# A change to a kernel

A Trainium2 kernel in raw Bass. Each change is traced through the code before it is run; then its result is given, and at the end why.

## The inputs

From the reference program:

~~~python
D_MODEL = 1024
BATCH = 1
SEQ = 512
DEPTH = 2
POOL_WIDTH = D_MODEL // 4
FOURIER_WIDTH = D_MODEL // 4
ATTN_WIDTH = D_MODEL // 2
POOL_WINDOWS = (2, 4, 8, 16)
N_POOL_GROUPS = len(POOL_WINDOWS)
POOL_GROUP_DIM = POOL_WIDTH // N_POOL_GROUPS
N_FOURIER_GROUPS = 4
FOURIER_GROUP_DIM = FOURIER_WIDTH // N_FOURIER_GROUPS
ATTN_HEADS = 4
ATTN_HEAD_DIM = ATTN_WIDTH // (2 * ATTN_HEADS)
ATTN_V_DIM = 2 * ATTN_HEAD_DIM
Q_BLOCK = 128
D_FF = 2816
IN_COLS = POOL_WIDTH + FOURIER_WIDTH + 3 * ATTN_WIDTH
NORM_EPS = 1e-6
HEAD_DIM = 64
N_HEADS_MOBA = 6
N_HEADS_DIL = 6
N_HEADS_MEM = 4
D_MOBA = N_HEADS_MOBA * HEAD_DIM
D_DIL = N_HEADS_DIL * HEAD_DIM
D_MEM = N_HEADS_MEM * HEAD_DIM
D_MIX = D_MOBA + D_DIL + D_MEM
D_IN = 4 * D_MOBA + 4 * D_DIL + 2 * D_MEM
N_MEM = 256
MOBA_BLOCK = 256
MOBA_TOPK = 3
MOBA_Q_CHUNK = 32
DIL_PATTERNS = ((128, 1), (512, 4), (2048, 16))
ROPE_THETA = 10000.0
EPS = 1e-6
_drawn_inputs = setup_inputs
def setup_inputs(seed=0):
    out = dict(first_inputs(seed))
    for name, value in second_inputs(seed + 1).items():
        if name != "x":
            out[name + "_2"] = value
    return out
def setup_inputs(seed=0):
    import zlib
    import numpy as np
    out = dict(_drawn_inputs(seed))
    spreads = {}
    factors = {'mem_2': 2.718, 'norm_g_2': 8.0, 'mem_norm_g_2': 8.0, 'qk_g_2': 8.0}
    for name, (base, spread) in spreads.items():
        noise = np.random.default_rng([zlib.crc32(name.encode()), seed]).standard_normal(out[name].shape)
        drawn = base * np.exp(spread * noise) if base else spread * noise
        out[name] = __import__('jax').numpy.asarray(drawn.astype(out[name].dtype))
    for name, factor in factors.items():
        out[name] = (out[name] * factor).astype(out[name].dtype)
    return out
~~~

## The kernel

This version passes the check below. Parts that the changes do not touch are left out, as marked.

~~~python
from contextlib import ExitStack
import math
import numpy as np
import concourse.bass as bass
from concourse import mybir
F32 = mybir.dt.float32
F32R = mybir.dt.float32r
ALU = mybir.AluOpType
ACT = mybir.ActivationFunctionType
AX_X = mybir.AxisListType.X
P = 128
D = 1024
T = 512
KB = D // P
TB = T // P
# ... lines 16 to 18 left out
PANEL = 2048
# ... lines 20 to 25 left out
MIX_PANELS = 12
# ... lines 27 to 35 left out
SUM_BANK = 4
HEADS1 = 4
UNITS1 = HEADS1 * TB
SLOPES = [2.0 ** (-8.0 * (i + 1) / HEADS1) for i in range(HEADS1)]
PAD = 8
# ... lines 41 to 45 left out
NC = 4 * P + 1
MIX_ORDER = (
    [("a", c, 0) for c in range(2)]
    + [("f", c, 1 if c else None) for c in range(2)]
# ... lines 50 to 64 stand in the diff
MEM_UNITS = 2 * TB
GROUP_PAIRS = GROUPS - 2
UNITS2 = MEM_UNITS + GROUP_PAIRS * TB
class Stage:
    def __init__(self, l, gi, branch):
        self.l, self.gi, self.branch = l, gi, branch
        self.memory = branch is None
# ... lines 72 to 94 left out
    before = None
# ... lines 96 to 100 left out
        before = here
# ... lines 102 to 141 left out
def build(nc, x, mem, stream, vecs1, vecs2, final_g, lamv, consts, dist, masks, recip, rope, out):
    ctx = ExitStack()
    with ctx:
        def sb(name, shape, dt=F32, stack=ctx):
            return stack.enter_context(nc.sbuf_tensor(name, shape, dt))
        def sem(name):
            return ctx.enter_context(nc.semaphore(name))
# ... lines 149 to 152 left out
        w_hi = sb("w_hi", [P, 2, PANEL], F32R)
        w_lo = sb("w_lo", [P, 2, PANEL], F32R)
# ... lines 155 to 168 left out
        hraw = sb("hraw", [P, 2, T])
# ... lines 170 to 173 left out
        tok_rstd = sb("tok_rstd", [P, TB])
        tick = sb("tick", [P, 1])
# ... lines 176 to 178 left out
        ffn = ExitStack()
        hid_hi = sb("hid_hi", [P, FB, T], F32R, ffn)
        hid_lo = sb("hid_lo", [P, FB, T], F32R, ffn)
        ffn.close()
        first = ExitStack()
        sb("first_hid", [P, FB * T + 14 * T], F32, first)
        mem_sb = sb("mem_sb", [P, TB, T], F32, first)
# ... lines 186 to 213 stand in the diff
        vp_hi = sb("vp_hi", [P, TB, 2, P], F32R, two)
        vp_lo = sb("vp_lo", [P, TB, 2, P], F32R, two)
        rope_sb = sb("rope_sb", [P, 2, T], F32, two)
# ... lines 217 to 237 left out
        ps = ctx.enter_context(nc.psum_tensor("ps", [P, 8, 512], F32))
# ... lines 239 to 245 left out
        panel_done = sem("panel_done")
# ... lines 247 to 254 left out
        rstd_turned = sem("rstd_turned")
# ... lines 256 to 261 left out
        unit_in = sem("unit_in")
# ... lines 263 to 268 left out
        unit_ready = sem("unit_ready")
        unit_hi = sem("unit_hi")
        unit_lo = sem("unit_lo")
        pooled = sem("pooled")
        bias_ready = sem("bias_ready")
        s_scores = sem("s_scores")
        s_max = sem("s_max")
        s_exp = sem("s_exp")
# ... lines 277 to 283 stand in the diff
        s_oguess = sem("s_oguess")
        s_y = sem("s_y")
        mem_sq = sem("mem_sq")
# ... lines 287 to 312 left out
        units1 = [(h, b) for h in range(HEADS1) for b in range(TB)]
        @block.sync
        def _(sp):
# ... lines 316 to 323 left out
            def turn(l, gi, j):
# ... lines 325 to 328 left out
                for i in range(4):
                    o, n = 32 * i, 32 * (i ^ 1)
                    sp.dma_start(hraw[o:o + 32, 1, :], xs[n:n + 32, j, :]).then_inc(turned, 16)
# ... lines 332 to 343 left out
        def _(gp):
            with gp.Fori(0, (ALL_PANELS + SPARE_PANELS) // 2) as i:
                for s in range(2):
                    for part in range(LO_PARTS):
# ... lines 348 to 350 left out
                        ins = gp.tensor_tensor(w_lo[:, s, c], raw[:, s, c], w_hi[:, s, c].bitcast(F32), ALU.subtract)
                    ins.then_inc(lo_split, 1)
        @block.tensor
        def _(pe):
            def three(dst, l_hi, l_lo, r_hi, r_lo, first, last):
                pe.matmul(dst, l_hi, r_hi, start=first, stop=False)
                pe.matmul(dst, l_hi, r_lo, start=False, stop=False)
                return pe.matmul(dst, l_lo, r_hi, start=False, stop=last)
            def panel(p):
                pe.wait_ge(lo_split, p + 1)
# ... lines 361 to 412 left out
            def project_out(p0, odd, ready, order=range(KB), begun=(0, 0, 0, 0)):
                for j in range(OUT_PANELS):
                    panel(p0 + j)
                    for g in range(2):
                        for i in range(begun[j], KB):
                            if j == 0 and g == 0:
                                ready(i)
                            mm = project(j, g, (odd + j) % 2, order[i], i)
                        if g == 0:
                            mm.then_inc(out_ready, 1)
                    mm.then_inc(panel_done, 1)
            def project(j, g, s, k, i):
                w = [t[:, s, :].rearrange("p (k g n) -> p k g n", k=KB, g=2) for t in (w_hi, w_lo)]
                return three(ps[:, DONE_ORDER[2 * j + g], :], w[0][:, k, g, :], w[1][:, k, g, :],
                             h_hi[:, k, :], h_lo[:, k, :], i == 0, i == KB - 1)
            def mixer1(l, n, p0):
                lo0 = NU * l
                def finish(i, mm):
                    mm.then_inc(unit_ready if MIX_UNITS[i][3] is None else panel_done, 1)
                def free_bank(i):
                    pe.wait_ge(unit_lo, lo0 + i - 3)
# ... lines 434 to 450 left out
                mm.then_inc(rstd_turned, 1)
# ... lines 452 to 454 left out
                for t in range(TB):
                    free_bank(i)
                    s = slice(P * t, P * t + P)
                    for c in range(2):
                        mm = three(ps[:, MIX_UNITS[i][2], 256 * c:256 * c + 256], f_hi[:, c, s], f_lo[:, c, s],
                                   w_hi[:, 1, 0:256], w_lo[:, 1, 0:256], True, True)
                    finish(i, mm)
# ... lines 462 to 483 stand in the diff
                            free_bank(i + t)
                        s = slice(P * t, P * t + P)
                        for k in range(KB // 2):
                            kk = KB // 2 * j + k
                            mm = three(ps[:, MIX_UNITS[i + t][2], :], h_hi[:, kk, s], h_lo[:, kk, s],
                                       w[0][:, k, :], w[1][:, k, :], kk == 0, kk == KB - 1)
                        if j == 1:
# ... lines 491 to 545 stand in the diff
                        pe.wait_ge(s_osq, HEADS1 * l + h + 1)
                        if h:
# ... lines 548 to 555 stand in the diff
                if c % 2 == 0:
                    panel(p + c // 2)
                w = chunk_slices(c // 2)
                for k in range(KB):
                    mm = three(ps[:, c, 0:width], w[0][:, k, c % 2, :], w[1][:, k, c % 2, :],
                               act_hi[:, k, :], act_lo[:, k, :], k == 0, k == KB - 1)
                mm.then_inc(panel_done if c % 2 else chunk_ready, 1)
# ... lines 563 to 592 left out
            def attention_step(here, before, s, produce):
                unit = lagged(here, before, s, 0)
                if unit:
# ... lines 596 to 598 left out
                    if u and stage.memory:
                        pe.wait_ge(t_exp, stage.u0 + u)
                    elif not stage.memory:
                        pe.wait_ge(t_exp if u == 0 and before.memory else t_max, stage.u0 + u)
                    scores(stage, u).then_inc(t_scores, 1)
                unit = lagged(here, before, s, LAG_OUT)
                if unit and ends_group(unit[1]):
                    stage, u = unit
                    pe.wait_ge(t_tlo, stage.u0 + u + 1)
# ... lines 608 to 613 left out
                if unit:
                    stage, u = unit
                    pe.wait_ge(t_att, stage.u0 + u + 1)
                    if not stage.memory:
                        pe.wait_ge(t_tlo, stage.u0 + u)
                    elif u >= 2:
                        pe.wait_ge(t_tlo, stage.u0 + u - 1)
                    for h in range(2):
                        for kb in range(stage.widths[u] // P):
                            if stage.memory:
                                n = 256 * h + P * kb
                                dst, src = ps[:, 2 + u % 2, n:n + P], att2[:, h, 256 * (u % 2) + P * kb:256 * (u % 2) + P * kb + P]
                            else:
                                dst, src = ps[:, 2 + h, P * kb:P * kb + P], att2[:, h, P * kb:P * kb + P]
# ... lines 628 to 746 left out
        def _(act):
# ... lines 748 to 752 left out
            def split_after(p, s):
                act.wait_ge(panel_done, p + 1)
                split(p + 2, s)
# ... lines 756 to 768 left out
            def gained(n, gain, last_panel=None, odd=0, h_used=False):
# ... lines 770 to 777 left out
                if h_used:
# ... lines 779 to 781 left out
                    act.wait_ge(panel_done, last_panel + 1)
# ... lines 783 to 811 left out
            def feed_forward(F, p0, odd, before_two=False):
                def two_silu(i):
                    for e in range(2):
                        split_after(p0 + 2 * i + e, (odd + e) % 2)
                        act.wait_ge(gate_in, FB * F + 2 * i + e + 1)
                        act.activation(hraw[:, e, :], hraw[:, e, :], ACT.Silu).then_inc(silu_ready, 1)
# ... lines 818 to 831 left out
                for d in range(DOWN_PANELS - 1):
                    split_after(pd + d, (odd + d) % 2)
                    if before_two and d == 7:
                        load_memory()
                        act.dma_start(mask[:].rearrange("p a n -> p (a n)"), masks).then_inc(in_two, 16)
                        act.dma_start(rope_sb[:].rearrange("p a n -> p (a n)"), rope).then_inc(in_two, 16)
# ... lines 838 to 850 stand in the diff
                        act.wait_ge(unit_ready, READY1 * l + READY_BEFORE[i + 1])
                    else:
                        act.wait_ge(panel_done, p0 + ends + 1)
                    src, scale = hraw[:, i % 2, :] if kind in NORMED else ps[:, bank, :], 1.0
                    if kind == "a":
# ... lines 856 to 867 stand in the diff
                        dst = h_hi[:, 2 + c, :]
# ... lines 869 to 876 stand in the diff
                    act.activation(bias[:, h % 2, :], dist_sb[:], ACT.Copy, scale=-SLOPES[h]).then_inc(bias_ready, 1)
# ... lines 878 to 884 stand in the diff
                        act.wait_ge(s_o, 2 * (HEADS1 * l + h + 1))
                        act.activation(sq[:, 0, :], ps[:, 6 + h % 2, :], ACT.Square).then_inc(s_osq, 1)
                    if s >= 7 and (s - 7) % TB == TB - 1 and s - 7 < UNITS1:
                        h = (s - 7) // TB
                        act.wait_ge(s_osum, HEADS1 * l + h + 1)
                        guesses(ps[:, 7 - h % 2, :], T, s_oguess)
                    if s < UNITS1:
                        act.wait_ge(s_max, u0 + s + 1)
                        for j in range(2):
                            ins = act.activation(prob1[:, s % 2, j, :], prob1[:, s % 2, j, :], ACT.Exp,
                                                 bias=nmx[:, s % 2, j:j + 1], accum_out=ssum[:, s % 2, j:j + 1])
                        ins.then_inc(s_exp, 1)
                        if s % TB == 0 and s // TB + 1 < HEADS1:
                            head_bias(s // TB + 1)
                    if 3 <= s <= UNITS1 + 2:
                        u = s - 3
                        h, b = units1[u]
# ... lines 902 to 910 stand in the diff
                w = slice(0, width)
                g = v2_all[:, bass.ds(gain, 1)]
                act.activation(xs[:, j, w], ps[:, bank, w], ACT.Copy, scale=g)
                act.activation(sq[:, j, w], ps[:, bank, w], ACT.Square).then_inc(hn_in, 1)
            def mean_square(i, j, bank, width):
                w = slice(0, width)
                act.wait_ge(hn_mm, i + 1)
                act.activation(ms[:, j, w], ps[:, bank, w], ACT.Identity, bias=eps).then_inc(hn_ms, 1)
# ... lines 919 to 925 left out
            def key_out(l, gi):
                p = BASE2 + LAYER2_PANELS * l + 2 * gi
                act.wait_ge(panel_done, p + 1)
# ... lines 929 to 932 left out
            def second_split(l, gi):
                p = BASE2 + LAYER2_PANELS * l + 2 * gi + 1
                act.wait_ge(panel_done, p + 1)
                split(p + 2, 1)
            def attention_step(here, before, s, produce):
# ... lines 938 to 941 left out
                if unit:
                    stage, u = unit
                    b, kbs = u % TB, stage.widths[u] // P
                    act.wait_ge(t_tr, stage.u0 + u + 1)
                    if b == 0 and (u or not stage.memory):
                        act.wait_ge(t_o, stage.outs0 + u // TB)
                    if stage.memory:
                        src = ps[:, 2 + u % 2, :].rearrange("p (h k n) -> p h k n", h=2, k=2)
                    else:
                        src = ps[:, 2:4, 0:P * kbs].rearrange("p h (k n) -> p h k n", k=kbs)
                    act.activation(pt_hi[:, :, 0:kbs, P * b:P * b + P], src, ACT.Copy).then_inc(t_thi, 1)
                unit = lagged(here, before, s, LAG_ATT)
                if unit and not unit[0].memory:
# ... lines 955 to 957 left out
                    act.wait_ge(t_tr, stage.u0 + u)
                    for h in range(2):
                        ins = act.activation(att2[:, h, w], prob2[:, h, w], ACT.Copy, scale=rsum[:, u % 2, h:h + 1])
                    ins.then_inc(t_att, 1)
                unit = lagged(here, before, s, 0)
                if unit:
                    stage, u = unit
                    act.wait_ge(t_max, stage.u0 + u + 1)
                    for h in range(2):
                        if stage.memory:
                            w, src = slice(256 * (u % 2), 256 * (u % 2) + 256), ps[:, h, 0:256]
                        else:
                            w = slice(0, stage.widths[u])
                            src = prob2[:, h, w]
                        ins = act.activation(prob2[:, h, w], src, ACT.Exp, bias=nmx[:, u % 2, h:h + 1],
                                             accum_out=ssum[:, u % 2, h:h + 1])
                    ins.then_inc(t_exp, 1)
# ... lines 975 to 978 left out
                if here and not here.memory and s == 4:
                    act.wait_ge(v_tr, 7 * here.l + here.gi)
                    for h in range(2):
                        c = slice(64 * h, 64 * h + 64)
                        ins = act.activation(vp_hi[:, :, h, c], ps[:, 5, :].rearrange("p (t n) -> p t n", t=TB)[:, :, c],
# ... lines 984 to 1071 left out
        def _(dve):
# ... lines 1073 to 1080 left out
            def remainder(dst, src, hi):
                return dve.tensor_tensor(dst, src, hi.bitcast(F32), ALU.subtract)
# ... lines 1083 to 1127 left out
            def feed_forward(n, F, p0, o0, next_n, next_gain):
                dve.wait_ge(guess_ready, n + 1)
                newton(T)
                def two_gated(i):
                    for e in range(2):
# ... lines 1133 to 1142 left out
                        remainder(hid_lo[:, c, :], sq[:, e:e + 1, :], hid_hi[:, c, :]).then_inc(hid_ready, 1)
# ... lines 1144 to 1173 left out
            def project_out(p0, o0, next_n=None, next_gain=None):
                update(lambda i: (panel_done, p0 + i // 2 + 1) if i % 2 else (out_ready, o0 + i // 2 + 1),
                       1.0, next_n, next_gain, KB)
            def pool_block(l, c):
                n = T + 2 * PAD
                up = slice(64, P)
                a = apad[:, c, :]
                w0, w1 = win[:, 0, :], win[:, 1, :]
                dve.tensor_tensor(w0[:, 1:n], a[:, 0:n - 1], a[:, 1:n], ALU.add)
                dve.drain()
                if c == 0:
                    dve.tensor_tensor(w1[up, 2:n - 1], w0[up, 1:n - 2], w0[up, 3:n], ALU.add)
                else:
                    dve.tensor_tensor(w1[:, 2:n - 1], w0[:, 1:n - 2], w0[:, 3:n], ALU.add)
                    dve.drain()
                    dve.tensor_tensor(w0[:, 4:n - 3], w1[:, 2:n - 5], w1[:, 6:n - 1], ALU.add)
                    dve.drain()
                    dve.tensor_tensor(w1[up, 8:n - 7], w0[up, 4:n - 11], w0[up, 12:n - 3], ALU.add)
                dve.drain()
                t = slice(PAD, PAD + T)
                if c == 0:
                    dve.wait_ge(in_mix, 32 * l + 32)
                for rows, w in ((slice(0, 64), w0), (up, w1)):
                    dve.tensor_tensor(hraw[rows, c, :], w[rows, t], rec_sb[rows, c, :], ALU.mult)
                dve.drain()
                dve.tensor_tensor(hraw[:, c, :], hraw[:, c, :], a[:, t], ALU.subtract)
                dve.drain()
                dve.tensor_copy(m_hi[:, c, :], hraw[:, c, :])
                dve.drain()
                remainder(m_lo[:, c, :], hraw[:, c, :], m_hi[:, c, :]).then_inc(pooled, 1)
            def mixer1(l, n, p0):
                dve.wait_ge(guess_ready, n + 1)
                newton(T)
                dve.engine_nop().then_inc(rstd_ready, 1)
# ... lines 1208 to 1247 stand in the diff
                        ins = remainder(h_lo[:, 2 + c, :], src, h_hi[:, 2 + c, :])
                    else:
                        ins = dve.scalar_tensor_tensor(out=h_lo[:, c, :], in0=src,
# ... lines 1251 to 1256 stand in the diff
                        h, b = units1[s]
                        dve.wait_ge(s_scores, u0 + s + 1)
                        if b == 0:
                            dve.wait_ge(bias_ready, HEADS1 * l + h + 1)
                        if s >= 2:
                            dve.wait_ge(s_att, u0 + s - 1)
                        dve.memset(tick[:], 0.0)
                        for j in range(2):
                            dve.tensor_tensor_reduce(prob1[:, s % 2, j, :], ps[:, 2 * (s % 2) + j, :],
                                                     bias[:, h % 2, T - P - P * b:2 * T - P - P * b],
                                                     1.0, -3e38, ALU.add, ALU.max, mx[:, s % 2, j:j + 1])
                        dve.drain()
                        dve.tensor_scalar(nmx[:, s % 2, :], mx[:, s % 2, :], -1.0, None, ALU.mult).then_inc(s_max, 1)
                    if 1 <= s <= UNITS1:
                        u = s - 1
                        dve.wait_ge(s_exp, u0 + u + 1)
                        if u >= 2:
                            dve.wait_ge(s_tr, u0 + u - 1)
                        dve.reciprocal(rsum[:, u % 2, :], ssum[:, u % 2, :])
                        dve.drain()
                        dve.tensor_scalar(att1[:, u % 2, :], prob1[:, u % 2, 0, :], rsum[:, u % 2, 0:1], None, ALU.mult)
                        dve.tensor_tensor(rsum[:, u % 2, 1:2], rsum[:, u % 2, 1:2], nlam_all[:, l:l + 1], ALU.mult)
                        dve.drain()
# ... lines 1280 to 1291 stand in the diff
                        newton(T)
                        dve.scalar_tensor_tensor(out=hraw[:, 0, :], in0=ps[:, 6 + h % 2, :], scalar=v1_all[:, NV1 * l + G_HEAD + h:NV1 * l + G_HEAD + h + 1],
                                                 in1=rstd, op0=ALU.mult, op1=ALU.mult)
                        dve.drain()
                        dve.tensor_copy(h_hi[:, 4 + h, :], hraw[:, 0, :])
                        dve.drain()
                        remainder(h_lo[:, 4 + h, :], hraw[:, 0, :], h_hi[:, 4 + h, :]).then_inc(s_y, 1)
# ... lines 1299 to 1307 left out
            def head_split(width, dst_hi, dst_lo):
# ... lines 1309 to 1311 left out
                remainder(dst_lo[:, :, w], xs[:, :, w], dst_hi[:, :, w]).then_inc(hn_out, 1)
            def attention_step(here, before, s, produce):
                unit = lagged(here, before, s, 0)
                if unit:
                    stage, u = unit
                    b, w = u % TB, slice(0, stage.widths[u])
                    dve.wait_ge(t_scores, stage.u0 + u + 1)
                    if stage.memory:
                        dve.tensor_reduce(mx[:, u % 2, :], ps[:, 0:2, w], AX_X, ALU.max)
                    else:
                        dve.wait_ge(t_att, stage.u0 + u - (u == 0 and before.memory))
# ... lines 1323 to 1328 left out
                if here and here.memory and s == 0:
                    dve.wait_ge(panel_done, BASE2 + LAYER2_PANELS * here.l + 4)
                    for c in range(2):
                        ins = dve.tensor_tensor(y[:, 6 + c, :], ps[:, 2 + c, :], scale2[:], ALU.mult)
                    ins.then_inc(gate_raw, 1)
# ... lines 1334 to 1339 left out
                if unit:
# ... lines 1341 to 1343 left out
                    dve.wait_ge(t_exp, stage.u0 + u + 1)
                    if stage.memory and u >= 2:
                        dve.wait_ge(t_tr, stage.u0 + u - 1)
                    ins = dve.reciprocal(rsum[:, u % 2, :], ssum[:, u % 2, :])
                    if stage.memory:
                        dve.drain()
                        for h in range(2):
                            ins = dve.tensor_scalar(att2[:, h, w], prob2[:, h, w], rsum[:, u % 2, h:h + 1], None, ALU.mult)
                        ins.then_inc(t_att, 1)
                    else:
                        ins.then_inc(t_rsum, 1)
                unit = lagged(here, before, s, LAG_TR)
                if unit:
                    stage, u = unit
                    q, kbs = slice(P * (u % TB), P * (u % TB) + P), stage.widths[u] // P
                    dve.wait_ge(t_thi, stage.u0 + u + 1)
                    if stage.memory:
                        src = ps[:, 2 + u % 2, :].rearrange("p (h k n) -> p h k n", h=2, k=2)
                    else:
                        src = ps[:, 2:4, 0:P * kbs].rearrange("p h (k n) -> p h k n", k=kbs)
# ... lines 1364 to 1419 left out
            def stack2(l):
# ... lines 1421 to 1459 left out
                def split_y(i):
# ... lines 1461 to 1466 left out
                    remainder(h_lo[:, k, :], y[:, k, :], h_hi[:, k, :]).then_inc(y_ready, 1)
# ... lines 1468 to 1484 left out
            dve.tensor_tensor(hraw[0:64, 0, 0:4], hraw[0:64, 1, 0:4], hraw[0:64, 1, 4:8], ALU.mult).then_inc(lam_in, 1)
# ... lines 1486 to 1518 left out
def weight_stream(inp, const):
    out = np.zeros((ALL_PANELS + SPARE_PANELS, P, PANEL), np.float32)
    at = 0
    def put(panels):
        nonlocal at
        out[at:at + len(panels), :, :panels.shape[2]] = panels
        at += len(panels)
    def feed_forward(gate, up, down):
        both = np.stack([gate.reshape(D, FB, P), up.reshape(D, FB, P)], 2).reshape(D, 2 * FF)
        put(blocks(both, 2 * P))
        put(down.reshape(DOWN_PANELS, 2, P, D).transpose(0, 2, 1, 3).reshape(DOWN_PANELS, P, PANEL))
    def out_blocks(w):
        put(blocks(w.reshape(D, KB, P)[:, DONE_ORDER].reshape(D, D), 2 * P))
    for l in range(LAYERS):
        feed_forward(inp["ffn1_w_gate"][l], inp["ffn1_w_up"][l], inp["ffn1_w_down"][l])
        w_in = blocks(inp["w_in"][l], 2 * P)
# ... lines 1535 to 1542 stand in the diff
            s = slice(64 * (g % 2), 64 * (g % 2) + 64)
            pool[s, g // 2, s] = inp["pool_w"][l][g]
        put(np.concatenate([four, pool.reshape(P, 2 * P)], 1)[None])
        out_blocks(inp["w_out"][l])
        feed_forward(inp["ffn2_w_gate"][l], inp["ffn2_w_up"][l], inp["ffn2_w_down"][l])
# ... lines 1548 to 1560 left out
def kernel(**inputs):
    import concourse.bacc as bacc
    from concourse.bass_utils import run_bass_kernel_spmd as run
    inp = {k: np.asarray(v) for k, v in inputs.items()}
# ... lines 1565 to 1594 left out
~~~

## The check

Each version is built for the chip and then run in the instruction-level simulator with its race detector on. The run must end, and the outputs must be finite and agree with the reference within bounds. A version can fail by a data race, a semaphore race, a deadlock, NaN or inf, wrong values, a read of memory that it has not written, or a refusal by the build. The simulator fills memory that was never written with NaN and refuses most reads of bytes that still belong to an earlier tile.

## Change 1, to the kernel above

~~~diff
--- before.py
+++ after.py
@@ -50,15 +50,19 @@
     + [("q", c, 2 + c // 2 if c % 2 else None) for c in range(4)]
     + [("fc", t, 4 if t == 3 else None) for t in range(4)]
     + [("k", c, 5 + c // 2 if c % 2 else None) for c in range(4)]
-    + [("yf", c, 8 if c else None) for c in range(2)]
-    + [("v", t, 10 if t == 3 else None) for t in range(4)]
-    + [("four", c, None) for c in range(2)]
-    + [("pool", c, 11 if c else None) for c in range(2)]
+    + [("v", t, 8 if t == 3 else None) for t in range(4)]
+    + [("yf", c, 10 if c else None) for c in range(2)]
+    + [("pool", c, None) for c in range(2)]
+    + [("four", c, 11 if c else None) for c in range(2)]
 )
-MIX_UNITS = [(kind, c, i % 4, ends) for i, (kind, c, ends) in enumerate(MIX_ORDER)]
-NORMED = ("a", "f", "q", "k", "v")
+BEFORE1 = 20
+MIX_UNITS = [(kind, c, i % 4 if i < BEFORE1 else 2 + c, ends) for i, (kind, c, ends) in enumerate(MIX_ORDER)]
+FILL_STEPS = {5: 20, 7: 21, 8: 22, 9: 23, 10: 24, 11: 25}
+WHOLE = ("q", "k", "v")
+NORMED = ("a", "f")
 NU = len(MIX_UNITS)
 NORMED_BEFORE = [sum(u[0] in NORMED for u in MIX_UNITS[:i]) for i in range(NU + 1)]
+SPLIT_BEFORE = [sum(u[0] not in WHOLE for u in MIX_UNITS[:i]) for i in range(NU + 1)]
 READY_BEFORE = [sum(u[3] is None for u in MIX_UNITS[:i]) for i in range(NU + 1)]
 READY1 = READY_BEFORE[NU]
 STEPS = 8
@@ -186,28 +190,25 @@
         mem_sqs = sb("mem_sqs", [P, TB, T], F32, first)
         first.close()
         mix = ExitStack()
-        q_hi = sb("q_hi", [P, HEADS1, T], F32R, mix)
-        q_lo = sb("q_lo", [P, HEADS1, T], F32R, mix)
-        k_hi = sb("k_hi", [P, HEADS1, T], F32R, mix)
-        k_lo = sb("k_lo", [P, HEADS1, T], F32R, mix)
-        v_hi = sb("v_hi", [P, TB, 512], F32R, mix)
-        v_lo = sb("v_lo", [P, TB, 512], F32R, mix)
+        q_sb = sb("q_sb", [P, HEADS1, T], F32, mix)
+        k_sb = sb("k_sb", [P, HEADS1, T], F32, mix)
+        v_sb = sb("v_sb", [P, TB, 512], F32, mix)
+        fc_hi = sb("fc_hi", [P, TB, 512], F32R, mix)
+        fc_lo = sb("fc_lo", [P, TB, 512], F32R, mix)
+        f_hi = sb("f_hi", [P, 2, T], F32R, mix)
+        f_lo = sb("f_lo", [P, 2, T], F32R, mix)
+        m_hi = sb("m_hi", [P, 2, T], F32R, mix)
+        m_lo = sb("m_lo", [P, 2, T], F32R, mix)
         bias = sb("bias", [P, 2, TOE], F32, mix)
         dist_sb = sb("dist_sb", [P, TOE], F32, mix)
-        four = ExitStack()
-        rec_sb = sb("rec_sb", [P, 2, T], F32, four)
-        f_hi = sb("f_hi", [P, 2, T], F32R, four)
-        f_lo = sb("f_lo", [P, 2, T], F32R, four)
-        apad = sb("apad", [P, 2, T + 2 * PAD], F32, four)
-        win = sb("win", [P, 2, T + 2 * PAD], F32, four)
-        m_hi = sb("m_hi", [P, 2, T], F32R, four)
-        m_lo = sb("m_lo", [P, 2, T], F32R, four)
-        four.close()
         prob1 = sb("prob1", [P, 2, 2, T], F32, mix)
+        pool = ExitStack()
+        rec_sb = sb("rec_sb", [P, 2, T], F32, pool)
+        apad = sb("apad", [P, 2, T + 2 * PAD], F32, pool)
+        win = sb("win", [P, 2, T + 2 * PAD], F32, pool)
+        pool.close()
         att1 = sb("att1", [P, 2, T], F32, mix)
-        at_hi = sb("at_hi", [P, TB, T], F32R, mix)
-        at_lo = sb("at_lo", [P, TB, T], F32R, mix)
-        fc_hi, fc_lo = v_hi, v_lo
+        at_sb = sb("at_sb", [P, TB, T], F32, mix)
         mix.close()
         two = ExitStack()
         memn = sb("memn", [P, KB, 256], F32, two)
@@ -277,7 +278,6 @@
         s_att = sem("s_att")
         s_tr = sem("s_tr")
         s_thi = sem("s_thi")
-        s_tlo = sem("s_tlo")
         s_o = sem("s_o")
         s_osq = sem("s_osq")
         s_osum = sem("s_osum")
@@ -462,22 +462,8 @@
                     i += 1
                 for j in (5, 6):
                     i = feature_major(i, j)
-                free_bank(i + 1)
-                for e in range(2):
-                    panel(p0 + 7 + e)
-                    w = [t[:, e, :].rearrange("p (t n) -> p t n", t=TB) for t in (w_hi, w_lo)]
-                    for c in range(2):
-                        s = slice(256 * c + P * e, 256 * c + P * e + P)
-                        for t in range(TB):
-                            mm = three(ps[:, MIX_UNITS[i + c][2], :], fc_hi[:, t, s], fc_lo[:, t, s],
-                                       w[0][:, t, :], w[1][:, t, :], e == 0 and t == 0, e == 1 and t == TB - 1)
-                        if e == 1:
-                            finish(i + c, mm)
-                    if e == 0:
-                        mm.then_inc(panel_done, 1)
-                i += 2
                 for j in range(2):
-                    panel(p0 + 9 + j)
+                    panel(p0 + 7 + j)
                     w = [t[:, j, :].rearrange("p (k n) -> p k n", k=KB // 2) for t in (w_hi, w_lo)]
                     for t in range(TB):
                         if j == 0:
@@ -491,55 +477,80 @@
                             finish(i + t, mm)
                     if j == 0:
                         mm.then_inc(panel_done, 1)
-                i += TB
-                panel(p0 + 11)
-                for c in range(2):
-                    free_bank(i)
-                    for k in range(2):
-                        s = slice(256 * k + P * c, 256 * k + P * c + P)
-                        mm = three(ps[:, MIX_UNITS[i][2], :], w_hi[:, 0, s], w_lo[:, 0, s],
-                                   f_hi[:, k, :], f_lo[:, k, :], k == 0, k == 1)
-                    finish(i, mm)
-                    i += 1
-                for c in range(2):
-                    free_bank(i)
-                    pe.wait_ge(pooled, 2 * l + c + 1)
-                    s = slice(512 + P * c, 512 + P * c + P)
-                    mm = three(ps[:, MIX_UNITS[i][2], :], w_hi[:, 0, s], w_lo[:, 0, s],
-                               m_hi[:, c, :], m_lo[:, c, :], True, True)
-                    finish(i, mm)
-                    i += 1
-                pe.wait_ge(unit_lo, lo0 + NU)
+                def yf(e, c, ts):
+                    w = [t[:, e, :].rearrange("p (t n) -> p t n", t=TB) for t in (w_hi, w_lo)]
+                    s = slice(256 * c + P * e, 256 * c + P * e + P)
+                    for t in ts:
+                        mm = three(ps[:, 2 + c, :], fc_hi[:, t, s], fc_lo[:, t, s],
+                                   w[0][:, t, :], w[1][:, t, :], e == 0 and t == 0, e == 1 and t == TB - 1)
+                    return mm
+                def fill(s):
+                    if s < 8:
+                        e, c, ts = s // 4, s // 2 % 2, range(2 * (s % 2), 2 * (s % 2) + 2)
+                        if s % 4 == 0:
+                            panel(p0 + 9 + e)
+                        mm = yf(e, c, ts)
+                        if s == 3:
+                            mm.then_inc(panel_done, 1)
+                    elif s < 10:
+                        c = s - 8
+                        if c == 0:
+                            panel(p0 + 11)
+                        pe.wait_ge(unit_lo, lo0 + 21 + c)
+                        pe.wait_ge(pooled, 2 * l + c + 1)
+                        w = slice(512 + P * c, 512 + P * c + P)
+                        mm = three(ps[:, 2 + c, :], w_hi[:, 0, w], w_lo[:, 0, w],
+                                   m_hi[:, c, :], m_lo[:, c, :], True, True)
+                    elif s < 12:
+                        c = s - 10
+                        pe.wait_ge(unit_lo, lo0 + 23 + c)
+                        for k in range(2):
+                            w = slice(256 * k + P * c, 256 * k + P * c + P)
+                            mm = three(ps[:, 2 + c, :], w_hi[:, 0, w], w_lo[:, 0, w],
+                                       f_hi[:, k, :], f_lo[:, k, :], k == 0, k == 1)
+                    elif UNITS1 <= s <= UNITS1 + 4 and s != UNITS1 + 3:
+                        ks = {UNITS1: (0, 1), UNITS1 + 1: (2, 3), UNITS1 + 2: (4, 5), UNITS1 + 4: (6,)}[s]
+                        if s == UNITS1:
+                            panel(p0 + MIX_PANELS)
+                            pe.wait_ge(s_max, u0 + UNITS1)
+                            pe.wait_ge(unit_lo, lo0 + NU)
+                        for k in ks:
+                            if k >= 4:
+                                pe.wait_ge(s_y, HEADS1 * l + k - 3)
+                            for g in range(2):
+                                project(0, g, 1, k, k)
+                    if s in FILL_STEPS:
+                        finish(FILL_STEPS[s], mm)
+                pe.wait_ge(unit_lo, lo0 + BEFORE1)
                 u0 = UNITS1 * l
                 for s in range(UNITS1 + 6):
                     if s < UNITS1:
                         h, b = units1[s]
-                        if s >= 2:
-                            pe.wait_ge(s_max, u0 + s - 1)
+                        if s >= 1:
+                            pe.wait_ge(s_max, u0 + s)
                         for j in range(2):
                             r, c = slice(64 * j, 64 * j + 64), slice(P * b, P * b + P)
-                            mm = three(ps[:, 2 * (s % 2) + j, :], q_hi[r, h, c], q_lo[r, h, c],
-                                       k_hi[r, h, :], k_lo[r, h, :], True, True)
+                            mm = pe.matmul(ps[:, j, :], q_sb[r, h, c], k_sb[r, h, :], start=True, stop=True)
                         mm.then_inc(s_scores, 1)
                     if 3 <= s <= UNITS1 + 2:
                         u = s - 3
                         pe.wait_ge(s_att, u0 + u + 1)
                         if u >= 2:
-                            pe.wait_ge(s_tlo, u0 + u - 1)
+                            pe.wait_ge(s_thi, u0 + u - 1)
                         for kb in range(TB):
                             mm = pe.transpose(ps[:, 4 + u % 2, P * kb:P * kb + P],
                                               att1[:, u % 2, P * kb:P * kb + P], const(C_ID))
                         mm.then_inc(s_tr, 1)
                     if s >= 5 and (s - 5) % 2 == 1 and s - 5 < UNITS1:
                         h, b = units1[s - 5]
-                        pe.wait_ge(s_tlo, u0 + s - 4)
+                        pe.wait_ge(s_thi, u0 + s - 4)
                         if h and b == 1:
                             pe.wait_ge(s_oguess, HEADS1 * l + h)
                         q = slice(P * (b - 1), P * (b + 1))
                         for kb in range(TB):
                             c = slice(P * h, P * h + P)
-                            mm = three(ps[:, 6 + h % 2, q], v_hi[:, kb, c], v_lo[:, kb, c],
-                                       at_hi[:, kb, q], at_lo[:, kb, q], kb == 0, kb == TB - 1)
+                            mm = pe.matmul(ps[:, 6 + h % 2, q], v_sb[:, kb, c], at_sb[:, kb, q],
+                                           start=kb == 0, stop=kb == TB - 1)
                         mm.then_inc(s_o, 1)
                     if s >= 6 and (s - 6) % TB == TB - 1 and s - 6 < UNITS1:
                         h = (s - 6) // TB
@@ -548,8 +559,9 @@
                             pe.wait_ge(s_y, HEADS1 * l + h)
                         pe.matmul(ps[:, 7 - h % 2, :], const(C_HEAD), sq[:, 0, :],
                                   start=True, stop=True).then_inc(s_osum, 1)
-                project_out(p0 + MIX_PANELS, 1,
-                            lambda k: pe.wait_ge(s_y, HEADS1 * l + k - 3) if k >= 4 else None)
+                    fill(s)
+                project_out(p0 + MIX_PANELS, 1, lambda k: pe.wait_ge(s_y, HEADS1 * l + k - 3),
+                            begun=(KB - 1, 0, 0, 0))
             def chunk_slices(s):
                 return [t[:, s, :].rearrange("p (k g n) -> p k g n", k=KB, g=2) for t in (w_hi, w_lo)]
             def mem_chunk(c, p, act_hi, act_lo, width):
@@ -838,13 +850,8 @@
             def mixer1(l, p0):
                 act.dma_start(dist_sb[:], dist).then_inc(in_mix, 16)
                 act.dma_start(rec_sb[:].rearrange("p a n -> p (a n)"), recip).then_inc(in_mix, 16)
-                for i, (kind, c, bank, ends) in enumerate(MIX_UNITS):
-                    if (kind, c) == ("yf", 0):
-                        split_after(p0 + 7, 0)
-                    if (kind, c) == ("v", 0):
-                        split_after(p0 + 9, 0)
-                    if ends is not None and (kind, c) not in (("a", 1), ("pool", 1)):
-                        split_after(p0 + ends, (ends + 1) % 2)
+                def unit_high(i):
+                    kind, c, bank, ends = MIX_UNITS[i]
                     if kind in NORMED:
                         act.wait_ge(unit_in, NORMED_BEFORE[NU] * l + NORMED_BEFORE[i + 1])
                     elif ends is None:
@@ -856,12 +863,6 @@
                         dst = apad[:, c, PAD:PAD + T]
                     elif kind in ("f", "yf"):
                         dst = f_hi[:, c, :]
-                    elif kind == "q":
-                        dst = q_hi[:, c, :]
-                    elif kind == "k":
-                        dst = k_hi[:, c, :]
-                    elif kind == "v":
-                        dst = v_hi[:, c, :]
                     elif kind == "fc":
                         dst = fc_hi[:, c, :]
                     elif kind == "four":
@@ -869,8 +870,14 @@
                     else:
                         dst, scale = h_hi[:, c, :], gain1(l, G_POOL)[:, c:c + 1]
                     act.activation(dst, src, ACT.Copy, scale=scale).then_inc(unit_hi, 1)
-                    if (kind, c) == ("pool", 1):
+                for i in range(BEFORE1):
+                    kind, c, bank, ends = MIX_UNITS[i]
+                    if (kind, c) == ("v", 0):
+                        split_after(p0 + 7, 0)
+                    if ends is not None and (kind, c) != ("a", 1):
                         split_after(p0 + ends, (ends + 1) % 2)
+                    if kind not in WHOLE:
+                        unit_high(i)
                 def head_bias(h):
                     if h >= 2:
                         act.wait_ge(s_max, UNITS1 * l + TB * (h - 1))
@@ -878,7 +885,7 @@
                 u0 = UNITS1 * l
                 act.wait_ge(in_mix, 32 * l + 32)
                 head_bias(0)
-                act.wait_ge(unit_lo, NU * l + NU)
+                act.wait_ge(unit_lo, NU * l + BEFORE1)
                 for s in range(UNITS1 + 7):
                     if s >= 6 and (s - 6) % TB == TB - 1 and s - 6 < UNITS1:
                         h = (s - 6) // TB
@@ -902,9 +909,16 @@
                         act.wait_ge(s_tr, u0 + u + 1)
                         if b % 2 == 0 and h:
                             act.wait_ge(s_o, 2 * (HEADS1 * l + h) - 1 + b // 2)
-                        act.activation(at_hi[:, :, P * b:P * b + P],
+                        act.activation(at_sb[:, :, P * b:P * b + P],
                                        ps[:, 4 + u % 2, :].rearrange("p (k n) -> p k n", k=TB),
                                        ACT.Copy).then_inc(s_thi, 1)
+                    if s - 1 in FILL_STEPS:
+                        i = FILL_STEPS[s - 1]
+                        unit_high(i)
+                        if MIX_UNITS[i][3] is not None:
+                            split_after(p0 + MIX_UNITS[i][3], (MIX_UNITS[i][3] + 1) % 2)
+                    if s == 4:
+                        split_after(p0 + 9, 0)
                 for j in range(OUT_PANELS - 1):
                     split_after(p0 + MIX_PANELS + j, (j + 1) % 2)
             def head_norm_in(j, bank, width, gain):
@@ -1208,40 +1222,37 @@
                 dve.memset(apad[:, :, 0:PAD], 0.0)
                 dve.memset(apad[:, :, PAD + T:], 0.0)
                 dve.drain()
-                for i, (kind, c, bank, ends) in enumerate(MIX_UNITS):
+                def unit_done(i):
+                    kind, c, bank, ends = MIX_UNITS[i]
+                    if ends is None:
+                        dve.wait_ge(unit_ready, READY1 * l + READY_BEFORE[i + 1])
+                    else:
+                        dve.wait_ge(panel_done, p0 + ends + 1)
+                def unit_whole(i):
+                    kind, c, bank, ends = MIX_UNITS[i]
                     src = ps[:, bank, :]
-                    if (kind, c) in (("q", 2), ("k", 1)):
-                        pool_block(l, int(kind == "k"))
+                    unit_done(i)
+                    if kind == "v":
+                        ins = dve.tensor_scalar(v_sb[:, c, :], src, tok_rstd[:, c:c + 1], None, ALU.mult)
+                    else:
+                        ins = dve.scalar_tensor_tensor(out=(q_sb if kind == "q" else k_sb)[:, c, :], in0=src,
+                                                       scalar=0.125 if kind == "q" else 1.0,
+                                                       in1=rstd, op0=ALU.mult, op1=ALU.mult)
+                    ins.then_inc(unit_lo, 1)
+                def unit_low(i):
+                    kind, c, bank, ends = MIX_UNITS[i]
+                    src = ps[:, bank, :]
+                    if kind in NORMED:
+                        unit_done(i)
+                        src = hraw[:, i % 2, :]
+                        dve.scalar_tensor_tensor(out=src, in0=ps[:, bank, :], scalar=1.0, in1=rstd,
+                                                 op0=ALU.mult, op1=ALU.mult).then_inc(unit_in, 1)
                         dve.drain()
-                    if (kind, c) == ("q", 0):
-                        dve.wait_ge(rstd_turned, l + 1)
-                        dve.tensor_copy(tok_rstd[:], ps[:, SUM_BANK, :].rearrange("p (t n) -> p t n", t=TB)[:, :, 0])
-                    if kind in NORMED:
-                        if ends is None:
-                            dve.wait_ge(unit_ready, READY1 * l + READY_BEFORE[i + 1])
-                        else:
-                            dve.wait_ge(panel_done, p0 + ends + 1)
-                        normed = hraw[:, i % 2, :]
-                        if kind == "v":
-                            ins = dve.tensor_scalar(normed, src, tok_rstd[:, c:c + 1], None, ALU.mult)
-                        else:
-                            ins = dve.scalar_tensor_tensor(out=normed, in0=src, scalar=0.125 if kind == "q" else 1.0,
-                                                           in1=rstd, op0=ALU.mult, op1=ALU.mult)
-                        ins.then_inc(unit_in, 1)
-                        dve.drain()
-                        src = normed
-                    dve.wait_ge(unit_hi, NU * l + i + 1)
+                    dve.wait_ge(unit_hi, SPLIT_BEFORE[NU] * l + SPLIT_BEFORE[i + 1])
                     if kind == "a":
-                        dve.memset(tick[:], 0.0).then_inc(unit_lo, 1)
-                        continue
-                    if kind in ("f", "yf"):
+                        ins = dve.memset(tick[:], 0.0)
+                    elif kind in ("f", "yf"):
                         ins = remainder(f_lo[:, c, :], src, f_hi[:, c, :])
-                    elif kind == "q":
-                        ins = remainder(q_lo[:, c, :], src, q_hi[:, c, :])
-                    elif kind == "k":
-                        ins = remainder(k_lo[:, c, :], src, k_hi[:, c, :])
-                    elif kind == "v":
-                        ins = remainder(v_lo[:, c, :], src, v_hi[:, c, :])
                     elif kind == "fc":
                         ins = remainder(fc_lo[:, c, :], src, fc_hi[:, c, :])
                     elif kind == "four":
@@ -1251,6 +1262,18 @@
                                                        scalar=v1_all[:, NV1 * l + G_POOL + c:NV1 * l + G_POOL + c + 1],
                                                        in1=h_hi[:, c, :].bitcast(F32), op0=ALU.mult, op1=ALU.subtract)
                     ins.then_inc(unit_lo, 1)
+                for i in range(BEFORE1):
+                    kind, c, bank, ends = MIX_UNITS[i]
+                    if (kind, c) in (("q", 2), ("k", 1)):
+                        pool_block(l, int(kind == "k"))
+                        dve.drain()
+                    if (kind, c) == ("q", 0):
+                        dve.wait_ge(rstd_turned, l + 1)
+                        dve.tensor_copy(tok_rstd[:], ps[:, SUM_BANK, :].rearrange("p (t n) -> p t n", t=TB)[:, :, 0])
+                    if kind in WHOLE:
+                        unit_whole(i)
+                    else:
+                        unit_low(i)
                 u0 = UNITS1 * l
                 for s in range(UNITS1 + 8):
                     if s < UNITS1:
@@ -1280,12 +1303,8 @@
                         dve.scalar_tensor_tensor(out=att1[:, u % 2, :], in0=prob1[:, u % 2, 1, :],
                                                  scalar=rsum[:, u % 2, 1:2], in1=att1[:, u % 2, :],
                                                  op0=ALU.mult, op1=ALU.add).then_inc(s_att, 1)
-                    if 3 <= s <= UNITS1 + 2:
-                        u = s - 3
-                        q = slice(P * units1[u][1], P * units1[u][1] + P)
-                        dve.wait_ge(s_thi, u0 + u + 1)
-                        remainder(at_lo[:, :, q], ps[:, 4 + u % 2, :].rearrange("p (k n) -> p k n", k=TB),
-                                  at_hi[:, :, q]).then_inc(s_tlo, 1)
+                    if s - 1 in FILL_STEPS:
+                        unit_low(FILL_STEPS[s - 1])
                     if s >= 8 and (s - 8) % TB == TB - 1 and s - 8 < UNITS1:
                         h = (s - 8) // TB
                         dve.wait_ge(s_oguess, HEADS1 * l + h + 1)
@@ -1535,8 +1554,8 @@
         put(w_in[:4])
         put(const["chan"][None])
         put(w_in[4:6])
+        put(inp["w_in"][l][:, 1536:].reshape(2, KB // 2, P, 512).transpose(0, 2, 1, 3).reshape(2, P, PANEL))
         put(const["seq"])
-        put(inp["w_in"][l][:, 1536:].reshape(2, KB // 2, P, 512).transpose(0, 2, 1, 3).reshape(2, P, PANEL))
         four = inp["fourier_w"][l].reshape(2, P, 2 * P).transpose(1, 0, 2).reshape(P, 4 * P)
         pool = np.zeros((P, 2, P), np.float32)
         for g in range(4):
~~~

### Trace

**Step 1. Hunks in order.**
- Tables: v moves ahead of yf, pool ahead of four. `BEFORE1 = 20`, late units use banks 2 + c, and `FILL_STEPS`, `WHOLE` and `SPLIT_BEFORE` are new.
- SBUF: q, k, v and at become single F32 tiles. fc, f and m get their own space. rec, apad and win lie over att1 and at_sb.
- `s_tlo` goes.
- PE: v uses panels p0+7 and p0+8. yf, pool, four and the start of the out projection move into `fill(s)`. Scores use banks 0 and 1 only, with single fp32 matmuls.
- ACT: `unit_high`, with splits inside the attention loop; at_sb is written whole.
- DVE: `unit_whole` and `unit_low`; the at remainder goes.
- Stream: v panels are placed before seq.

**Step 2. Unit numbering.** a 0-1, f 2-3, q 4-7, fc 8-11, k 12-15, v 16-19, so BEFORE1 = 20 is exact. yf is 20-21, pool 22-23, four 24-25, NU = 26. `SPLIT_BEFORE[26]` = 26 - 12 = 14, and ACT runs `unit_high` on 8 units before the loop and 6 inside it, 14 per layer. `NORMED_BEFORE[26]` = 4, matching four `unit_in` increments. DVE raises `unit_lo` once per unit in index order, 26 per layer.

**Step 3. Weights.** The stream holds 4 + 1 + 2 = 7 panels, then v at 7-8, seq at 9-10, four/pool at 11. PE reads slots j for 7+j, e for 9+e, 0 for 11 and 1 for 12. ACT splits: before v0, `split_after(p0 + 7, 0)` gives panel 9 in slot 0; v3 ends 8, giving panel 10 in slot 1; `s == 4` gives 11 in slot 0; unit 21 (ends 10) gives 12 in slot 1; unit 25 (ends 11) gives 13 in slot 0. Every slot matches its reader. `panel_done` for 9 comes at fill 3, for 10 at fill 7, for 11 at fill 11, once each.

**Step 4. Score banks.** Is one pair of banks enough? PE at s = 1 waits `s_max` ≥ u0+1, at s = 15 ≥ u0+15. DVE raises `s_max` after both reduces and a drain, so banks 0 and 1 are read before being overwritten. The two row halves write different banks, which avoids the row-tile collision described in the Trainium skill's "PSUM — Partial Sum Buffer".

**Step 5. Banks 2 and 3.** v2 and v3 used them; `pe.wait_ge(unit_lo, lo0 + BEFORE1)` precedes fill 0. yf0 accumulates in bank 2 at s = 0, 1, 4, 5 and yf1 in bank 3 at s = 2, 3, 6, 7, each with one start at e = 0, t = 0. The interleaving is between banks, so one start does not clear the other's bits. Pool 0 at s = 8 waits `unit_lo` 21 (unit 20 gone); s = 9 waits 22; four at 10 and 11 waits 23 and 24. Each is the last reader of its bank, because DVE reads after ACT by `unit_hi`.

**Step 6. f tile reuse.** yf rewrites f_hi and f_lo, which fc read. Unit 20 is consumed only after fill 5, and PE matmuls complete in order, after fc. four reads f after `unit_lo` ≥ 23, past both yf units. fc_hi and fc_lo are complete at 20.

**Step 7. Does the new traffic deadlock?** PE at s = 8 needs unit 20, handled by ACT and DVE at s = 6; they need scores 6 and transpose u = 3, issued by PE at s = 6. PE at s = 9 needs unit 21, done by DVE at s = 8. That needs `unit_hi` from ACT at s = 8, after `s_max` 9 (raised early in the same DVE step), `s_tr` 6 (PE s = 8) and `panel_done` from fill 7. PE s = 9 also waits `s_osq`; ACT s = 9 begins with it and needs `s_o` 2, from PE s = 8. PE s = 10 waits `s_oguess` 1, ACT s = 10, fed by `s_osum` of PE s = 9. ACT's `s == 4` split needs fill 3 only. No cycle.

**Step 8. SBUF overlay.** mix: q, k, v 24576 bytes, fc 16384, f 8192, m 8192, bias and dist 3·4·TOE, prob1 8192, and then the larger of the pool stack, 4096 + 4224 + 4224 = 12544, and att1 with at_sb, 12288. Without bias and dist this is 78080. Before: 49152 + 28928 = 78080. The peak is unchanged.

**Step 9. Who still uses the overlaid bytes?** att1 is written by DVE after both pool_blocks, with drains, on the same queue. at_sb is written by ACT after `s_tr`, which follows `s_att`, so after the last apad and win reads. The recip DMA has moved within the old hid area; DVE reads rec_sb after `in_mix`. The end of the preceding feed-forward is not fully printed.

**Step 10. hraw.** q, k and v no longer go through it. a and f alternate halves, and `unit_hi` orders ACT's read before reuse. pool_block writes it after drains; the drain after the block covers m_lo's read. Late units read PSUM, so the head output at s = 11 shares hraw with nobody. tok_rstd is copied at q0 and read at v0 with pool_block drains between.

**Step 11. s_tlo removed.** Transposes wait `s_thi` u0+u-1, ACT having read bank 4 + u%2 of u-2. Output waits `s_thi` for the even/odd pair: at s = 6, u0+2. ACT's reuse of at_sb keeps `s_o`. at_sb has no DVE reader or writer now, so nothing else is owed.

**Step 12. Operands.** q_sb and k_sb are both F32 over 64 rows, 512 output columns in one bank; at_sb against v_sb likewise, 256 columns. fp32 replaces a three-term split, so precision should not fall. tensor_scalar and scalar_tensor_tensor each read one PSUM tensor.

**Step 13. Early projection.** At s = 16 PE waits panel p0+12, all `s_max` and all `unit_lo`. k = 0-3 use h_hi 0-3, complete at 26; k = 4, 5 wait `s_y` 1 and 2; k = 6 waits 3 at s = 20, raised by DVE at s = 19. `begun` 7 leaves k = 7 with `s_y` 4. Does the destination collide with transposes in banks 4, 5 or outputs in 6, 7? `DONE_ORDER[0]` and `[1]` stand in lines left out. The `s_max` wait fits banks 0 and 1, and banks 2 and 3 are free as well; only 4 to 7 would break it. h_hi written by then is not touched again.

**Step 14. Weighing.** Counts, slots, banks and overlay close on printed lines. The riskiest new access is the early `project(0, g, 1, k, k)`, covered by `pe.wait_ge(s_max, u0 + UNITS1)` and `pe.wait_ge(unit_lo, lo0 + NU)` if its banks are among 0 to 3. The next is pool 0 into bank 2, closed by `pe.wait_ge(unit_lo, lo0 + 21 + c)`. The forecast is a pass, with the unseen bank order as the main doubt.

Verdict before the run: it passes the check (chance of passing: 80 in 100).

### Result

The version failed with a data race.

~~~text
PsumBankConflict: PSUM bank conflict (core 0): DVE READ(ps) and the earlier PE WRITE(ps) both use PSUM bank 2, partitions 0-31, and nothing orders them: the earlier instruction is PE instruction #2012 and engine DVE is only synchronized with PE instructions through #2010.
Prior Instruction I-1685 :  PE Matmult out=[dt.float32@ps_set+1024:[[4096, 128], [1, 512]]] in=[dt.float32r@w_lo_set+1024:[[4096, 128], [1, 512]], dt.float32r@fc_hi_set+1024:[[2048, 128], [1, 128]]] start_tensor_calc=False stop_tensor_calc=False tile_size=(128, 128) tile_position=(0, 0) 
Current Instruction I-11107 : DVE TENSOR_TENSOR_REDUCE_ADD_MAX out=[dt.float32@prob1_set+1024:[[2048, 128], [1, 512]], dt.float32@mx_set+2:[[4, 128], [1, 1]]] in=[dt.float32@ps_set+1024:[[4096, 128], [1, 512]], dt.float32@bias_set+256:[[1792, 128], [1, 512]], -300000000000000000000000000000000000000, 1] isa_opcode=174 verify=True op_name=TENSOR_TENSOR_REDUCE_ADD_MAX rd1_en=True subdim=0 shape=CustomDveShape.TTSS imm2=0.0 row=1 perf_max=0 stateful=False 
~~~

## Trying a fix

The message sets a PE write of PSUM bank 2, PE #2012, against DVE's `tensor_tensor_reduce`, which is ordered only behind PE #2010. Both `ps_set+1024` offsets are 2·512, so bank 2. Destination `prob1_set+1024` and `bias_set+256` give j = 0, b = 1 and s = 1 or 9, and beside the write of `fill(1)` it is s = 1. The change's `mm = pe.matmul(ps[:, j, :], ...)` puts those scores in bank 0, but the kept DVE operand `ps[:, 2 * (s % 2) + j, :]` reads banks 2 and 3 at odd s. `w_lo_set+1024` with `fc_hi_set+1024` is t = 2 of `yf` in `fill(1)`, issued after `s_scores`. A wait would still leave DVE reducing Fourier sums. DVE must read bank j; restoring alternate banks in PE would hit `yf` instead. The other printed score user, ACT's Exp, reads `prob1`.

~~~diff
--- before.py
+++ after.py
@@ -1286,5 +1286,5 @@
                         dve.memset(tick[:], 0.0)
                         for j in range(2):
-                            dve.tensor_tensor_reduce(prob1[:, s % 2, j, :], ps[:, 2 * (s % 2) + j, :],
+                            dve.tensor_tensor_reduce(prob1[:, s % 2, j, :], ps[:, j, :],
                                                      bias[:, h % 2, T - P - P * b:2 * T - P - P * b],
                                                      1.0, -3e38, ALU.add, ALU.max, mx[:, s % 2, j:j + 1])
~~~

`s_scores` now orders each reduce behind the matmuls it reads, and the PE wait for `s_max` at least `u0 + s` protects banks 0 and 1 before the next pair. Banks 2 and 3 stay with the fills. No count or space changes. Still open are the early projection's banks in the unprinted `DONE_ORDER`, and the overlay of `rec_sb`, `apad` and `win` against the preceding feed-forward, which the early stop may have hidden. A pass is more likely than not. Chance of passing: 82 in 100.

The patched version passed the check.

The pass confirms that the scores and their reader now agree, and that neither the early projection nor the overlay that the forecast left open trips the check; the patched version was not run on a chip. The patch cures the fault: it corrects the operand, adds no wait and gives up no part of the change. No other printed reader of the scores' banks in this mixer needs mending.

## Why change 1 failed

A reader must name the PSUM bank that its producer wrote; a semaphore orders accesses but moves no data. Before the change, the same DVE line matched PE's alternating destination, and no late unit wrote PSUM beside it.

A chip would be harmed: odd units would take v, yf, pool or four data for scores, and the Trainium skill's "PSUM — Partial Sum Buffer" says that a TensorE write overlapping a VectorE read of one bank and quadrant raises `PSUM_COLLISION`. That follows from code and page; it was not run.

The trace in hindsight. Step 4 went wrong. It says "DVE raises `s_max` after both reduces and a drain, so banks 0 and 1 are read before being overwritten". The wait counts were right, but the banks of the reduce were assumed from PE's new destination; the operand, on an untouched line between two hunks, was never quoted.

Step 5 is false as well. It says of the late units "Each is the last reader of its bank", leaving out the reduce at odd s. Step 14's "Counts, slots, banks and overlay close on printed lines" inherits both, and it put the main doubt on the unseen bank order, which had no part in this failure. The byte sums of step 8 (78080 both ways) and the fill steps and slots of steps 3 and 7 recount correctly.

To carry over. When a change moves a matmul's PSUM destination to other banks, evaluate the bank expression of every reader of that result, unchanged lines between hunks included, for an even and an odd trip. Do the same before giving the freed banks to another writer.
